# A change to a kernel

A Trainium2 kernel in Tile for eight cores. Each change is traced through the code before it is run; then its result is given, and at the end why.

## The inputs

From the reference program:

~~~python
D_MODEL = 1024
BATCH = 1
SEQ = 256
DEPTH = 1
DEC_BATCH = 1
DEC_SEQ = 256
PAST_LEN = 128
H_GDN = 8
DK_GDN = 128
DV_GDN = 128
W_GDN = H_GDN * DV_GDN
CONV_K = 5
CHUNK = 64
H_MLA = 8
Q_LORA = 384
KV_LORA = 256
D_NOPE = 128
D_ROPE = 64
D_V_MLA = 128
W_MLA = H_MLA * D_V_MLA
ROPE_THETA = 10000.0
Q_BLOCK = 128
H_MEM = 4
D_MEM = 128
W_MEM = H_MEM * D_MEM
N_MEM = 256
N_BRANCH = 3
EPS = 1e-6
W_QKV = H_GDN * (2 * DK_GDN + DV_GDN)
SPLIT_SIZES = (W_QKV, 4 * H_GDN, W_GDN, Q_LORA, KV_LORA + D_ROPE, W_MLA, W_MEM, W_MEM, N_BRANCH * D_MODEL)
D_IN = sum(SPLIT_SIZES)
kernel_name = "hybrid_gdn_mla_memory_encoder"
_drawn_inputs = setup_float32
def setup_float32(seed: int = 0) -> dict:
    key = jax.random.key(0)
    ks = jax.random.split(key, 24)
    f32 = jnp.float32
    def nrm(k, shape, fan_in):
        return jax.random.normal(k, shape, f32) * fan_in ** -0.5
    def gain(k, shape):
        return 1.0 + 0.02 * jax.random.normal(k, shape, f32)
    dt = jnp.exp(jax.random.uniform(ks[6], (DEPTH, 2, H_GDN), f32, math.log(1e-3), math.log(0.1)))
    return {
        "x_prompt": jax.random.normal(ks[0], (BATCH, SEQ, D_MODEL), f32),
        "x_sample": jax.random.normal(ks[1], (DEC_BATCH, DEC_SEQ, D_MODEL), f32),
        "mem_prompt": jax.random.normal(ks[2], (BATCH, N_MEM, D_MODEL), f32),
        "mem_sample": jax.random.normal(ks[3], (DEC_BATCH, N_MEM, D_MODEL), f32),
        "attn_norm_gain": gain(ks[4], (DEPTH, D_MODEL)),
        "w_in": nrm(ks[5], (DEPTH, D_MODEL, D_IN), D_MODEL),
        "conv_w": nrm(ks[7], (DEPTH, CONV_K, W_QKV), CONV_K),
        "a_log": jnp.log(jax.random.uniform(ks[8], (DEPTH, 2, H_GDN), f32, 1.0, 16.0)),
        "dt_bias": dt + jnp.log(-jnp.expm1(-dt)),
        "gdn_norm_gain": gain(ks[9], (DEPTH, DV_GDN)),
        "q_norm_gain": gain(ks[10], (DEPTH, Q_LORA)),
        "w_q_up": nrm(ks[11], (DEPTH, Q_LORA, H_MLA * (D_NOPE + D_ROPE)), Q_LORA),
        "kv_norm_gain": gain(ks[12], (DEPTH, KV_LORA)),
        "w_kv_up": nrm(ks[13], (DEPTH, KV_LORA, H_MLA * (D_NOPE + D_V_MLA)), KV_LORA),
        "mem_norm_gain": gain(ks[14], (DEPTH, D_MODEL)),
        "w_mem_kv": nrm(ks[15], (DEPTH, D_MODEL, 2 * W_MEM), D_MODEL),
        "w_br_gdn": nrm(ks[16], (DEPTH, W_GDN, D_MODEL), W_GDN),
        "w_br_mla": nrm(ks[17], (DEPTH, W_MLA, D_MODEL), W_MLA),
        "w_br_mem": nrm(ks[18], (DEPTH, W_MEM, D_MODEL), W_MEM),
        "w_out": nrm(ks[19], (DEPTH, D_MODEL, D_MODEL), D_MODEL),
        "final_norm_gain": gain(ks[20], (D_MODEL,)),
    }
def setup_float32(seed=0):
    import zlib
    import numpy as np
    out = dict(_drawn_inputs(seed))
    spreads = {}
    factors = {'attn_norm_gain': 5.648,
     'gdn_norm_gain': 8.0,
     'q_norm_gain': 8.0,
     'kv_norm_gain': 8.0,
     'mem_norm_gain': 8.0,
     'final_norm_gain': 2.947}
    for name, (base, spread) in spreads.items():
        noise = np.random.default_rng([zlib.crc32(name.encode()), seed]).standard_normal(out[name].shape)
        drawn = base * np.exp(spread * noise) if base else spread * noise
        out[name] = __import__('jax').numpy.asarray(drawn.astype(out[name].dtype))
    for name, factor in factors.items():
        out[name] = (out[name] * factor).astype(out[name].dtype)
    return out
def setup_inputs():
    return {k: jnp.asarray(v).astype(jnp.bfloat16) for k, v in setup_float32(0).items()}
~~~

## The kernel

This version passes the check below. Parts that the changes do not touch are left out, as marked.

~~~python
from contextlib import ExitStack
import numpy as np
import ml_dtypes
import concourse.bass as bass
from concourse import mybir
AF = mybir.ActivationFunctionType
OP = mybir.AluOpType
BF = mybir.dt.bfloat16
F16 = mybir.dt.float16
F32 = mybir.dt.float32
U8 = mybir.dt.uint8
RG = [list(range(8))]
EPS = 1e-6
LN_EXP = "natural_log_exp_and_others"
def input_shard_spec():
    ax = ("core_a", "core_b", "hbm")
    return {
        "mem_prompt": (None, ax, None),
        "mem_sample": (None, ax, None),
        "a_log": (None, None, ax),
        "dt_bias": (None, None, ax),
    }
# ... lines 23 to 45 left out
def kernel(tc, ins, outs):
# ... lines 47 to 54 left out
    SYNC = mybir.DependencyInfo(mybir.DependencyClass.Sync, mybir.DependencyReason.SCHED_ONLY)
    NOSYNC = mybir.DependencyInfo(mybir.DependencyClass.NoSync, mybir.DependencyReason.SCHED_ONLY)
    ET = mybir.EngineType
    def after(a, b, how=SYNC):
        tc.add_manual_dep(a.ins, b.ins.name, how, reason="order")
    with tc.sbuf_pool(name="sb", bufs=1) as sb, tc.psum_pool(name="psc", bufs=4) as pc, tc.psum_pool(name="psf", bufs=4) as pf_, \
# ... lines 61 to 64 left out
        def S(shape, dt, name, tag=None, bufs=None):
            if tag is None:
                return sb.tile(shape, dt, name=name)
            return sb.tile(shape, dt, name=name, tag=tag, bufs=bufs)
        def PS(name, dt=F32):
            return pc.tile([128, 512] if dt == F32 else [128, 1024], dt, name=name, tag="ps")
        def PF(name, dt=F32):
            return pf_.tile([128, 512] if dt == F32 else [128, 1024], dt, name=name, tag="pf")
        hist = []
        tanhs = []
        def load(out, in_, dep=None):
            d = nc.sync.dma_start(out=out, in_=in_)
            if dep is not None:
                after(d, dep)
            if len(hist) >= 3:
                after(d, hist[-3])
            hist.append(d)
            return d
        def wcols(name, src, n, off, nk=8, tag=None, dep=None):
            t = S([128, nk, n], BF, name, tag, 1)
            load(t[:], src[:, off].rearrange("(k p) c -> p k c", p=128), dep)
            return t
        def dcol(base, width=128):
            return bass.ds(pid * width + base, width)
        def flat2(ap):
            return ap.rearrange("p s t -> p (s t)")
# ... lines 91 to 139 left out
        ident = cb[:, 0, :]
# ... lines 141 to 167 left out
        def st_sq(t):
            nc.scalar.activation(junk[:], xa[t][:, 0:512], AF.Square, accum_out=ssx[t][:, 0:1])
            nc.vector.tensor_tensor_reduce(out=junkv[:], in0=xa[t][:, 512:1024], in1=xa[t][:, 512:1024], scale=1.0, scalar=0.0,
                                           op0=OP.mult, op1=OP.add, accum_out=ssx[t][:, 1:2])
        def st_add(t):
            nc.vector.tensor_tensor(ssx[t][:, 2:3], ssx[t][:, 0:1], ssx[t][:, 1:2], op=OP.add)
        def st_ln(t):
            nc.scalar.activation(ssx[t][:, 3:4], ssx[t][:, 2:3], AF.Ln, scale=1.0 / 1024, bias=epst[:, 0:1])
            nc.scalar.activation(ssx[t][:, 0:1], ssx[t][:, 3:4], AF.Exp, scale=-0.5)
            nc.gpsimd.tensor_tensor(xg[t][:], xa[t][:, 512:1024], gb[:], op=OP.mult)
        def st_rs(t):
            nc.vector.tensor_scalar(dg[t][:], id16[:], ssx[t][:, 0:1], None, op0=OP.mult)
            for hf in range(2):
                ph = PS(f"ph{t}{hf}")
                ph4 = ph[:].rearrange("p (k t) -> p k t", k=4)
                for k in range(4):
                    src = xa[t][:, k * 128:(k + 1) * 128] if hf == 0 else xg[t][:, k * 128:(k + 1) * 128]
                    nc.tensor.matmul(ph4[:, k, :], src, dg[t][:], start=True, stop=True)
                phs[t, hf] = ph4
        def st_ev(t):
            for hf in range(2):
                dst = hT[:, 4 * hf:4 * hf + 4, t // 2, (t % 2) * 128:(t % 2 + 1) * 128]
                if hf == 0:
                    nc.vector.tensor_tensor(dst, phs[t, 0], cols[:, 0:4].unsqueeze(2).to_broadcast([128, 4, 128]), op=OP.mult)
                else:
                    nc.scalar.copy(dst, phs[t, 1])
        def st_ab(t):
            for k in range(8):
                nc.tensor.matmul(psab[:, t * 32:(t + 1) * 32],
                                 hT[:, k, t // 2, (t % 2) * 128:(t % 2 + 1) * 128], wab[:, k, :],
                                 start=(k == 0), stop=(k == 7))
        wz = S([128, 512], BF, "wz")
        nc.vector.memset(wz[:], 0.0)
        def warm(n):
            psw = PF("psw")
            for _ in range(n):
                nc.tensor.matmul(psw[:], wz[:, 0:128], wz[:], start=True, stop=True)
# ... lines 205 to 229 left out
        st_ev(3)
        def proj(w, ps, by_seq=False):
            if by_seq:
                for s in range(2):
                    for k in range(8):
                        nc.tensor.matmul(ps[:, s * 256:(s + 1) * 256], w[:, k, :], hT[:, k, s, :], start=(k == 0), stop=(k == 7))
            else:
                for k in range(8):
                    nc.tensor.matmul(ps[:], w[:, k, :], flat2(hT[:, k, :, :]), start=(k == 0), stop=(k == 7))
        def projg(w, ps, k0=0):
            for k in range(k0, 8):
                nc.tensor.matmul(ps[:], w[:, k, :], flat2(hT[:, k, :, :]), start=(k == 0), stop=(k == 7))
                if k == 3:
                    yield
# ... lines 244 to 251 left out
        def gather_tok(dst, src):
            with tc.collective(replica_groups=RG, shared_outs=[dst[:]], sems=1) as cc:
                (recv,) = cc.sems
                inc = 0
                for s in range(2):
                    inc += cc.remote_dma_broadcast_einops(
                        dst[:, :, s, :].rearrange("p k (r t) -> p k r t", r=8),
                        src[:, :, s * 32:(s + 1) * 32], remote_sem=recv, repeat="R p k t -> S p k R t")
                cc.wait_inc(recv, inc, acquire=[dst[:]])
        def gather(dst, src, pat="R p f -> S p R f"):
            with tc.collective(replica_groups=RG, shared_outs=[dst[:]], sems=1) as cc:
                (recv,) = cc.sems
                inc = cc.remote_dma_broadcast_einops(dst[:], src, remote_sem=recv, repeat=pat)
                cc.wait_inc(recv, inc, acquire=[dst[:]])
# ... lines 266 to 270 left out
        def preset(l):
            for d in range(2):
                for s in range(2):
                    nc.gpsimd.tensor_copy(Vb[l][d][s][:], idb)
                    if l == 0:
                        nc.gpsimd.tensor_copy(W1[d][s][:], idb)
        def mkdiag(t, eng):
            for j in range(5):
                n = 5 * t + j
                eng.tensor_scalar(diag[:, n, :], ident, cols[:, 22 + n:23 + n], None, op0=OP.mult)
# ... lines 281 to 312 left out
        gpos = S([128, 4, 2], BF, "gpos")
        nc.vector.tensor_tensor(gpos[:], sp[:, :, 0:2], gsf[:, 0, :].unsqueeze(1).to_broadcast([128, 4, 2]), op=OP.mult)
        dgm = S([64, 64], F16, "dgm")
        nc.vector.tensor_scalar(dgm[:], id16[0:64, 0:64], rm[:, 0:1], None, op0=OP.mult)
        hown = S([128, 8, 2, 32], F16, "hown")
        nc.vector.tensor_copy(hown[:], hT[:, :, :, bass.ds(pid_v * 32, 32)])
        act = [None] * 3
        sl_in = {}
        def conv(t):
            p2 = PS(f"cv{t}")
            for j in range(5):
                nc.tensor.matmul(p2[:], diag[:, 5 * t + j, :], xpad[t][:, :, j:j + 256], start=(j == 0), stop=(j == 4))
            th = S([128, 512], F32, f"th{t}", "th", 2)
            i = nc.scalar.activation(th[:], p2[:], AF.Tanh, scale=0.5)
            tanhs.append(i)
            sl_in[t] = (th, p2)
        def silu(t):
            th, p2 = sl_in[t]
            o = S([128, 512], BF, f"sil{t}")
            nc.vector.scalar_tensor_tensor(o[:], th[:], 1.0, p2[:], op0=OP.add, op1=OP.mult)
            act[t] = o
        pq = PF("pq")
        def pqk(a, b):
            for k in range(a, b):
                nc.tensor.matmul(pq[:], wq[:, k, :], flat2(hT[:, k, :, :]), start=(k == 0), stop=(k == 7))
        conv(1)
        psg = PS("psg")
        for s in range(2):
            t0, t1 = 2 * s, 2 * s + 1
            nc.tensor.matmul(psg[:, t0 * 2:t0 * 2 + 1], tri[0], gpos[:, t0, 0:1], start=True, stop=True)
            nc.tensor.matmul(psg[:, t1 * 2:t1 * 2 + 1], tri[0], gpos[:, t1, 0:1], start=True, stop=False)
            nc.tensor.matmul(psg[:, t1 * 2:t1 * 2 + 1], ones, gpos[:, t0, 0:1], start=False, stop=True)
            nc.tensor.matmul(psg[:, t1 * 2 + 1:t1 * 2 + 2], tri[1], gpos[:, t1, 1:2], start=True, stop=True)
            nc.tensor.matmul(psg[:, t0 * 2 + 1:t0 * 2 + 2], tri[1], gpos[:, t0, 1:2], start=True, stop=False)
            nc.tensor.matmul(psg[:, t0 * 2 + 1:t0 * 2 + 2], ones, gpos[:, t1, 1:2], start=False, stop=True)
        gcol = S([128, 8], F32, "gcol")
        nc.vector.tensor_copy(gcol[:], psg[:, 0:8])
        beta = S([128, 4, 2], F32, "beta")
        nc.scalar.activation(beta[:], sp[:, :, 2:4], AF.Exp, scale=-1.0)
        pm = PF("pmem")
        pm8 = pm[:].rearrange("p (k t) -> p k t", k=8)
        for k in range(8):
            nc.tensor.matmul(pm8[:, k, :], memx[:, k * 128:(k + 1) * 128], dgm[:], start=True, stop=True)
        nc.vector.tensor_tensor(mown[:], pm8, cols[:, 8:16].unsqueeze(2).to_broadcast([128, 8, 64]), op=OP.mult)
        gather_tok(memT, mown)
        D = [[None, None], [None, None]]
        def decay(d, s):
            t0, t1 = 2 * s, 2 * s + 1
            g0 = gpos[:, t0, d:d + 1].to_broadcast([128, 128])
            g1 = gpos[:, t1, d:d + 1].to_broadcast([128, 128])
            pd = PS(f"pd{d}{s}")
            ga, gb = (g0, g1) if d == 0 else (g1, g0)
            fa, fb = (0, 2) if d == 0 else (2, 0)
            def sl(n):
                return pd[:, n * 128:(n + 1) * 128]
            nc.tensor.matmul(sl(fa), ga, tri[d], start=True, stop=False)
            nc.tensor.matmul(sl(fa), ident, big[d], start=False, stop=True)
            nc.tensor.matmul(sl(1), ga, ones, start=True, stop=False)
            nc.tensor.matmul(sl(1), gb, tri[d], start=False, stop=True)
            nc.tensor.matmul(sl(fb), ga, ones, start=True, stop=False)
            nc.tensor.matmul(sl(fb), gb, tri[d], start=False, stop=False)
            nc.tensor.matmul(sl(fb), ident, big[d], start=False, stop=True)
            Dt = S([128, 3, 128], BF, f"D{d}{s}")
            lo = 0 if d == 0 else 1
            ca = gcol[:, (t0 if d == 0 else t1) * 2 + d:(t0 if d == 0 else t1) * 2 + d + 1]
            cbb = gcol[:, (t1 if d == 0 else t0) * 2 + d:(t1 if d == 0 else t0) * 2 + d + 1]
            D[d][s] = Dt
            nc.scalar.activation(Dt[:, lo:lo + 2, :].rearrange("p a b -> p (a b)"), pd[:, lo * 128:(lo + 2) * 128], AF.Exp, scale=-1.0, bias=ca)
            nc.scalar.activation(Dt[:, fb, :], sl(fb), AF.Exp, scale=-1.0, bias=cbb)
            D[d][s] = Dt
        decay(0, 0)
        decay(1, 0)
        silu(1)
        kT = act[1]
        sqk = S([128, 512], BF, "sqk")
        nc.vector.tensor_tensor(sqk[:], kT[:], kT[:], op=OP.mult)
        psA = {}
        def gram(s, rhs, nm):
            ps = (PF if nm == "Q" else PS)(f"ps{nm}{s}")
            for j in range(2):
                nc.tensor.matmul(ps[:, j * 256:(j + 1) * 256], kT[:, s * 256 + j * 128:s * 256 + (j + 1) * 128],
                                 rhs[:, s * 256:(s + 1) * 256], start=True, stop=True)
            psA[nm, s] = ps
# ... lines 396 to 404 left out
        ssk = S([128, 4], F32, "ssk")
        nc.vector.tensor_scalar(ssk[:], psk[:, 0:4], 4e-6, None, op0=OP.add)
        rk2 = S([128, 4], F32, "rk2")
        nc.vector.reciprocal(rk2[:], ssk[:])
        nbp = S([128, 4, 2], F32, "nbp")
        nc.vector.scalar_tensor_tensor(nbp[:], beta[:], -1.0, rk2[:].unsqueeze(2).to_broadcast([128, 4, 2]), op0=OP.mult, op1=OP.mult)
        NT = [S([128, 2, 3, 128], BF, f"NT{d}") for d in range(2)]
        PT = [S([128, 2, 3, 128], BF, f"PT{d}") for d in range(2)]
        Ab = [S([128, 256], BF, f"Ab{s}") for s in range(2)]
        Qb = [S([128, 4, 128], BF, f"Qb{s}") for s in range(2)]
        def blk(d, s, j):
            return NT[d][:, s, 2 * j, :]
        def msk(d, l):
            return masks[:, d, l, :].unsqueeze(1).to_broadcast([128, 2, 128])
        def p2(ps, h=0):
            return ps[:, h * 256:(h + 1) * 256].rearrange("p (a b) -> p a b", a=2)
        pipes = [(s, d) for s in range(2) for d in range(2)]
        Tc, TTc = {}, {}
        pv = PF("pv")
        def nt(s):
            for d in range(2):
                for j in range(2):
                    nc.vector.scalar_tensor_tensor(
                        NT[d][:, s, 2 * j, :], psA["A", s][:, 384 * j:384 * j + 128], nbp[:, 2 * s + j, d:d + 1],
                        D[d][s][:, 2 * j, :], op0=OP.mult, op1=OP.mult)
            nc.scalar.copy(Ab[s][:], psA["A", s][:, 128:384])
        def lev0(s):
            pus = []
            for d in range(2):
                pu = PS(f"pu0{d}{s}")
                for j in range(2):
                    nc.tensor.matmul(p2(pu)[:, j, :], blk(d, s, j), ident, start=True, stop=True)
                pus.append(pu)
            for d in range(2):
                nc.vector.copy_predicated(W1[d][s][:], msk(1 - d, 0), NT[d][:, s, 0:3:2, :])
                Tc[s, d], TTc[s, d] = Vb[0][d][s], W1[d][s]
            r = None
            for d in range(2):
                r = nc.vector.copy_predicated(Vb[0][d][s][:], msk(d, 0), p2(pus[d]))
            return r
        def levU(l, s):
            for d in range(2):
                pu = PS(f"pu{l}{d}{s}")
                for j in range(2):
                    nc.tensor.matmul(p2(pu)[:, j, :], blk(d, s, j), Tc[s, d][:, j, :], start=True, stop=True)
                nc.vector.copy_predicated(Vb[l][d][s][:], msk(d, l), p2(pu))
        def vhalf(h):
            for k in range(4 * h, 4 * h + 4):
                nc.tensor.matmul(pv[:], wv[:, k, :], flat2(hT[:, k, :, :]), start=(k == 0), stop=(k == 7))
        nt(0)
        lev0(0)
        pqk(4, 8)
        nc.scalar.copy(xpad[0][:, :, 2:258], pq[:].rearrange("p (s t) -> p s t", s=2))
        nt(1)
        vhalf(0)
        levU(1, 0)
        vhalf(1)
        v0i = lev0(1)
        nc.scalar.copy(xpad[2][:, :, 2:258], pv[:].rearrange("p (s t) -> p s t", s=2))
        nc.gpsimd.tensor_copy(pair[:], cb[:, 8, :])
        sqs = S([128, 4], F32, "sqs")
        nc.gpsimd.tensor_tensor(sqs[:], ssk[:], half[:], op=OP.pow)
        def offdiag(s):
            for d in range(2):
                nc.gpsimd.tensor_tensor(NT[d][:, s, 1, :], Ab[s][:, d * 128:(d + 1) * 128], D[d][s][:, 1, :], op=OP.mult)
        def pscore(s):
            nc.scalar.copy(Qb[s][:].rearrange("p a b -> p (a b)"), psA["Q", s][:])
        def pscore2(s):
            for d in range(2):
                a, n = (0, 0) if d == 0 else (2, 1)
                nc.gpsimd.tensor_tensor(PT[d][:, s, n:n + 2, :], Qb[s][:, a:a + 2, :], D[d][s][:, n:n + 2, :], op=OP.mult)
                a, n = (3, 2) if d == 0 else (0, 0)
                nc.gpsimd.tensor_tensor(PT[d][:, s, n, :], Qb[s][:, a, :], D[d][s][:, n, :], op=OP.mult)
        for l in range(4, 7):
            preset(l)
        offdiag(0)
        offdiag(1)
        lat = S([128, 384], F16, "lat")
        latT = S([128, 6, 2, 256], F16, "latT")
        lown = S([128, 6, 64], F16, "lown")
        def lat_head():
            psl = PF("psl")
            for k in range(8):
                nc.tensor.matmul(psl[0:64, 0:384], flat2(hown[:, k, :, :]), wlat[:, k, 0:384], start=(k == 0), stop=(k == 7))
                nc.tensor.matmul(psl[64:128, 0:320], flat2(hown[:, k, :, :]), wlat[:, k, 384:704], start=(k == 0), stop=(k == 7))
            sql = S([128, 2], F32, "sql")
            lo, hi = slice(0, 64), slice(64, 128)
            nc.scalar.activation(junk[lo, 0:384], psl[lo, 0:384], AF.Square, accum_out=sql[lo, 0:1])
            nc.scalar.activation(junk[hi, 0:256], psl[hi, 0:256], AF.Square, scale=(384.0 / 256.0) ** 0.5, accum_out=sql[hi, 0:1])
            nc.vector.tensor_scalar(sql[:, 1:2], sql[:, 0:1], 1.0 / 384.0, EPS, op0=OP.mult, op1=OP.add)
            rl = S([128, 1], F32, "rl")
            nc.gpsimd.tensor_tensor(rl[:], sql[:, 1:2], mhalf[:, 0:1], op=OP.pow)
            kr = S([128, 2, 64], F32, "kr")
            nc.vector.tensor_tensor(kr[hi, 0, :], psl[hi, 256:320], tokt[hi, 0:64], op=OP.mult)
            nc.vector.tensor_tensor(kr[hi, 1, 0:32], psl[hi, 288:320], tokt[hi, 64:96], op=OP.mult)
            nc.vector.tensor_tensor(kr[hi, 1, 32:64], psl[hi, 256:288], tokt[hi, 96:128], op=OP.mult)
            nc.vector.tensor_tensor(lat[hi, 256:384].rearrange("p (a b) -> p a b", a=2), kr[hi, 0:1, :].to_broadcast([64, 2, 64]),
                                    kr[hi, 1:2, :].to_broadcast([64, 2, 64]), op=OP.add)
            R["lat"] = (psl, rl)
        def lat_mid():
            psl, rl = R["lat"]
            lo, hi = slice(0, 64), slice(64, 128)
            nc.scalar.activation(lat[lo, :], psl[lo, 0:384], AF.Copy, scale=rl[lo, 0:1])
            nc.scalar.activation(lat[hi, 0:256], psl[hi, 0:256], AF.Copy, scale=rl[hi, 0:1])
        def lat_tail():
            pslt = PF("pslt", F16)
            pslt6 = pslt[:, 0:384].rearrange("p (k j t) -> p k j t", k=3, j=2)
            for k in range(3):
                nc.tensor.transpose(pslt[:, k * 128:(k + 1) * 128], lat[:, k * 128:(k + 1) * 128], id16[:])
            nc.vector.tensor_tensor(lown[:, 0:3, :], pslt6[:, :, 0, :], cols[:, 16:19].unsqueeze(2).to_broadcast([128, 3, 64]), op=OP.mult)
            nc.vector.tensor_tensor(lown[:, 3:5, :], pslt6[:, 0:2, 1, :], cols[:, 19:21].unsqueeze(2).to_broadcast([128, 2, 64]), op=OP.mult)
            li_ = nc.vector.tensor_copy(lown[:, 5, :], pslt6[:, 2, 1, :])
            late_loads(li_)
            gather_tok(latT, lown)
        wmk = wmv = wbm = wbe = wbg = None
        xm = S([128, 2, 256], BF, "xm", "xa1", 1)
        fg = S([128, 256], BF, "fg", "xa0", 1)
        def late_loads(dep):
# ... lines 523 to 530 left out
            for q in range(4):
                ps_, qs_ = slice(32 * q, 32 * q + 32), slice(256 * q, 256 * q + 256)
                nc.sync.dma_start(out=xm[ps_, 0, :], in_=ins["x_prompt"][0, bass.ds(pid * 32, 32), qs_])
                nc.sync.dma_start(out=xm[ps_, 1, :], in_=ins["x_sample"][0, bass.ds(pid * 32, 32), qs_])
                nc.sync.dma_start(out=fg[ps_, :], in_=ins["final_norm_gain"][qs_].unsqueeze(0).to_broadcast([32, 256]))
        wout = S([128, 8, 1024], BF, "wout")
        wov = ins["w_out"][0].rearrange("(k p) c -> p k c", p=128)
        def load_wout():
            for r in range(4):
                load(wout[:, 2 * r:2 * r + 2, :], wov[:, 2 * r:2 * r + 2, :], R["g"] if r == 0 else None)
        def p4(ps):
            return ps[:].rearrange("p (a b) -> p a b", a=4)
        def silu2(ps, name):
            th = S([128, 512], F32, name + "t", "th", 2)
            tanhs.append(nc.scalar.activation(th[:], ps[:], AF.Tanh, scale=0.5))
            R[name] = (th, ps)
        def silu2b(name):
            th, ps = R[name]
            o = S([128, 512], BF, name)
            nc.vector.scalar_tensor_tensor(o[:], th[:], 1.0, ps[:], op0=OP.add, op1=OP.mult)
            return o
        R = {}
        zg = S([128, 512], BF, "zg")
        ggh = S([128, 1], F32, "ggh")
        tg = [S([128, 512], F32, f"tg{b}") for b in range(3)]
        oma = S([128, 8, 512], BF, "oma", "oma", 1)
        oea = S([128, 8, 256], BF, "oea", "dgo", 1)
        m12 = S([128, 512], F32, "m12", "mf", 3)
        sel_t = nc.tensor.snap(pid_t % 2) if hasattr(nc.tensor, "snap") else pid_t % 2
        def f_z():
            ps = PF("pzg")
            yield from projg(wzg, ps)
            silu2(ps, "zg0")
            yield
            ps = PF("pzm")
            yield from projg(wzm, ps)
            zg0 = silu2b("zg0")
            nc.vector.tensor_scalar(ggh[:], cols[:, 21:22], -0.5, None, op0=OP.mult)
            nc.vector.tensor_scalar(zg[:], zg0[:], ggh[:, 0:1], None, op0=OP.mult)
            silu2(ps, "zm")
            yield
            R["zm"] = silu2b("zm")
        def gmm(b, h):
            gpart(b, 4 * h, 4 * h + 4)
        def gpart(b, k0, k1):
            if k0 == 0:
                R["pg", b] = PF(f"pg{b}")
            ps = R["pg", b]
            for k in range(k0, k1):
                m = nc.tensor.matmul(ps[:], wg[b][:, k, :], flat2(hT[:, k, :, :]), start=(k == 0), stop=(k == 7))
                if (b, k) == (1, 0):
                    R["g"] = m
                    load_wout()
        def gtanh(b):
            tanhs.append(nc.scalar.activation(tg[b][:], R["pg", b][:], AF.Tanh, scale=0.5))
        def smax(name):
            ps, scale = R[name]
            mx = S([128, 2], F32, name + "m")
            nc.vector.reduce_max(mx[:], ps[:].rearrange("p (a b) -> p a b", a=2), axis=mybir.AxisListType.X)
            nb = S([128, 2], F32, name + "n")
            nc.vector.tensor_scalar(nb[:], mx[:], -scale, None, op0=OP.mult)
            R[name] = (ps, scale, nb)
        def sexp(name):
            ps, scale, nb = R[name]
            sm = S([128, 2], F32, name + "s")
            p = S([128, 2, 256], BF, name + "p")
            for t in range(2):
                tanhs.append(nc.scalar.activation(p[:, t, :], ps[:, t * 256:(t + 1) * 256], AF.Exp, scale=scale, bias=nb[:, t:t + 1], accum_out=sm[:, t:t + 1]))
            R[name] = (p, sm)
        def snorm(name):
            p, sm = R[name]
            rs = S([128, 2], F32, name + "r")
            nc.vector.tensor_scalar(sm[:], sm[:], 2.0, None, op0=OP.mult)
            nc.vector.reciprocal(rs[:], sm[:])
            for t in range(2):
                nc.vector.tensor_scalar(p[:, t, :], p[:, t, :], rs[:, t:t + 1], None, op0=OP.mult)
        def stransp(name, copy=True):
            p, _ = R[name]
            pst_ = PF(name + "P", BF)
            for kk in range(2):
                for t in range(2):
                    nc.tensor.transpose(pst_[:, kk * 256 + t * 128:kk * 256 + (t + 1) * 128], p[:, t, kk * 128:(kk + 1) * 128], ident)
            R[name + "P"] = pst_
            if copy:
                scopy(name)
        def scopy(name, cp=nc.vector.tensor_copy):
            pst_ = R[name + "P"]
            pT = S([128, 2, 256], BF, name + "T")
            cp(pT[:].rearrange("p a b -> p (a b)"), pst_[:, 0:512])
            R[name + "T"] = pT
        def lt(k):
            return flat2(latT[:, k, :, :])
        def f_mla_up():
# ... lines 624 to 626 left out
            vm = S([128, 4, 128], BF, "vm")
            pkn = PF("pkn")
            for k in range(2):
                R["up"] = nc.tensor.matmul(pkn[:], wkvup[:, k, 0:128], lt(3 + k), start=(k == 0), stop=(k == 1))
            nc.scalar.copy(kn[:], pkn[:])
            pqn = PF("pqn")
            for k in range(3):
                nc.tensor.matmul(pqn[:], wqup[:, k, 0:128], lt(k), start=(k == 0), stop=(k == 2))
            nc.scalar.copy(qn[:], pqn[:])
            yield
            pqp = PF("pqp")
            for k in range(3):
                nc.tensor.matmul(pqp[:], wqup[:, k, 128:256], lt(k), start=(k == 0), stop=(k == 2))
            nc.vector.tensor_tensor(qp[:].rearrange("p (s t) -> p s t", s=2), pqp[:].rearrange("p (s t) -> p s t", s=2),
                                    qcs[:].unsqueeze(1).to_broadcast([128, 2, 256]), op=OP.mult)
            pvm = PF("pvm")
            for t in range(4):
                for k in range(2):
# ... lines 645 to 649 left out
        def score(s):
            pss = PF(f"pss{s}")
            for t in range(2):
                o = pss[:, t * 256:(t + 1) * 256]
                qs = slice(s * 256 + t * 128, s * 256 + (t + 1) * 128)
                nc.tensor.matmul(o, R["qn"][:, qs], R["kn"][:, s * 256:(s + 1) * 256], start=True, stop=False)
                nc.tensor.matmul(o, R["qp"][:, qs], latT[:, 5, s, :], start=False, stop=True)
            R[f"sm{s}"] = (pss, 192.0 ** -0.5)
        def omul():
            pom = PF("pom")
            for s in range(2):
                for kk in range(2):
                    nc.tensor.matmul(pom[:, s * 256:(s + 1) * 256], R["vm"][:, 2 * s + kk, :], R[f"sm{s}T"][:, kk, :], start=(kk == 0), stop=(kk == 1))
            R["pom"] = pom
        def omul2():
            pom = R["pom"]
            om = S([128, 512], BF, "om")
            nc.vector.tensor_tensor(om[:], pom[:], R["zm"][:], op=OP.mult)
            gather(oma, om[:])
        def f_qx():
            pqm, pze = PF("pqm"), PF("pze")
            for k in range(8):
                nc.tensor.matmul(pqm[:, 0:256], wqm[:, k, :], hT[:, k, bass.ds(sel_t, 1), :], start=(k == 0), stop=(k == 7))
            qx = S([128, 256], F16, "qx")
            nc.scalar.copy(qx[:], pqm[:, 0:256])
            yield
            for k in range(8):
# ... lines 677 to 679 left out
            ze = S([128, 256], BF, "ze")
            nc.vector.scalar_tensor_tensor(ze[:], zet[:], 1.0, pze[:, 0:256], op0=OP.add, op1=OP.mult)
            R.update(qx=qx, ze=ze)
            yield
        def f_kx():
            pmk, pmv = PF("pmk"), PF("pmv")
            for k in range(8):
                nc.tensor.matmul(pmk[:, 0:256], wmk[:, k, :], memT[:, k, bass.ds(sel_t, 1), :], start=(k == 0), stop=(k == 7))
            kx, vx = S([128, 256], F16, "kx"), S([128, 2, 128], BF, "vx")
            nc.scalar.copy(kx[:], pmk[:, 0:256])
            yield
            for t in range(2):
# ... lines 692 to 698 left out
        def scorex():
            psx = PF("psx")
            for t in range(2):
                nc.tensor.matmul(psx[:, t * 256:(t + 1) * 256], R["qx"][:, t * 128:(t + 1) * 128], R["kx"][:], start=True, stop=True)
            R["smx"] = (psx, 128.0 ** -0.5)
        def oemul():
            poe = PF("poe")
            for kk in range(2):
                nc.tensor.matmul(poe[:, 0:256], R["vx"][:, kk, :], R["smxT"][:, kk, :], start=(kk == 0), stop=(kk == 1))
            oe = S([128, 256], BF, "oe")
            nc.vector.tensor_tensor(oe[:], poe[:, 0:256], R["ze"][:], op=OP.mult)
            R["oe"] = oe
        def f_br():
            pbm = PF("pbm")
            for r in range(8):
                nc.tensor.matmul(pbm[:], wbm[:, r, :], oma[:, r, :], start=(r == 0), stop=(r == 7))
                if r == 3:
                    yield
            m1 = S([128, 512], F32, "m1", "mf", 3)
            nc.vector.scalar_tensor_tensor(m1[:], tg[1][:], 1.0, pbm[:], op0=OP.add, op1=OP.mult)
            yield
            pbe = PF("pbe")
            for s in range(2):
                for m in range(4):
                    nc.tensor.matmul(pbe[:, s * 256:(s + 1) * 256], wbe[:, m, :], oea[:, 2 * m + s, :], start=(m == 0), stop=(m == 3))
            m2 = S([128, 512], F32, "m2", "mf", 3)
            nc.vector.scalar_tensor_tensor(m2[:], tg[2][:], 1.0, pbe[:], op0=OP.add, op1=OP.mult)
            nc.vector.tensor_tensor(m12[:], m1[:], m2[:], op=OP.add)
            yield
        def chain():
            yield from f_z()
            yield from f_qx()
            yield from f_mla_up()
            yield from f_kx()
            yield from f_br()
        def mid(l):
            if l == 2:
                conv_q(4, 5)
                F(1)
            elif l == 3:
                F(1)
            elif l == 4:
                smax("sm0")
                smax("sm1")
                F(1)
            elif l == 5:
                gtanh(1)
                snorm("sm0")
                snorm("sm1")
                F(1)
            else:
                omul()
                silu_v()
                snorm("smx")
                gmm(2, 1)
        def post(l):
            if l == 1:
                pass
            elif l == 2:
                tanh_q()
                F(2)
            elif l == 3:
                score(0)
                score(1)
            elif l == 4:
                sexp("sm0")
                sexp("sm1")
                gmm(1, 0)
                gmm(1, 1)
            elif l == 5:
                stransp("sm0")
                scorex()
                stransp("sm1")
                smax("smx")
                tanh_v()
                sexp("smx")
                gmm(2, 0)
            else:
                stransp("smx")
                omul2()
                gtanh(2)
                nc.scalar.preload_act_table_set(LN_EXP)
        fillers = chain()
        def F(n=1):
            for _ in range(n):
                next(fillers, None)
        def conv_v():
            acc = [S([128, 2, 256], F32, f"cva{j}", "mf", 3) for j in range(2)]
            pr = S([128, 2, 256], F32, "cvp", "mf", 3)
            for j in range(5):
                w = cols[:, 32 + j:33 + j].unsqueeze(2).to_broadcast([128, 2, 256])
                nc.gpsimd.tensor_tensor((pr if j else acc[0])[:], xpad[2][:, :, j:j + 256], w, op=OP.mult)
                if j:
                    nc.gpsimd.tensor_tensor(acc[j % 2][:], acc[(j + 1) % 2][:], pr[:], op=OP.add)
            R["cv"] = acc[0]
        def tanh_v():
            a = R["cv"][:].rearrange("p s t -> p (s t)")
            th = S([128, 512], F32, "th2", "th", 2)
            thi = nc.scalar.activation(th[:], a, AF.Tanh, scale=0.5)
            tanhs.append(thi)
            R["tv"] = (th, a)
        def silu_v():
            th, a = R["tv"]
            act[2] = S([128, 512], BF, "sil2")
            nc.vector.scalar_tensor_tensor(act[2][:], th[:], 1.0, a, op0=OP.add, op1=OP.mult)
        accq = S([128, 2, 256], F32, "accq")
        def conv_q(a, b):
            for j in range(a, b):
                w = cols[:, 22 + j:23 + j]
                if j == 0:
                    nc.vector.tensor_scalar(accq[:], xpad[0][:, :, 0:256], w, None, op0=OP.mult)
                else:
                    nc.vector.scalar_tensor_tensor(accq[:], xpad[0][:, :, j:j + 256], w, accq[:], op0=OP.mult, op1=OP.add)
        def tanh_q():
            th = S([128, 512], F32, "th0", "th", 2)
            tanhs.append(nc.scalar.activation(th[:], flat2(accq[:]), AF.Tanh, scale=0.5))
            o = S([128, 512], BF, "sil0")
            nc.vector.scalar_tensor_tensor(o[:], th[:], 1.0, flat2(accq[:]), op0=OP.add, op1=OP.mult)
            act[0] = o
        for l in range(1, 7):
            if l > 1:
                levU(l, 0)
            if l == 1:
                lat_head()
            else:
                levU(l, 1)
                mid(l)
            for (s, d) in pipes:
                if l == 1 and (s, d) == (1, 0):
                    levU(1, 1)
                    F(1)
                V = Vb[l][d][s]
                pt = PS(f"pt{l}{d}{s}")
                TTo = TTc[s, d]
                for j in range(2):
                    nc.tensor.matmul(p2(pt, 0)[:, j, :], V[:, j, :], TTo[:, j, :], start=True, stop=True)
                if l < 6:
                    for j in range(2):
                        nc.tensor.matmul(p2(pt, 1)[:, j, :], TTo[:, j, :], V[:, j, :], start=True, stop=True)
                    n = S([128, 2, 2, 128], BF, f"T{l}{d}{s}", f"T{d}{s}", 2)
                    nc.scalar.copy(n[:].rearrange("p a b c -> p (a b c)"), pt[:])
                    TTc[s, d], Tc[s, d] = n[:, 0], n[:, 1]
                else:
                    n = S([128, 2, 128], BF, f"T{l}{d}{s}")
                    nc.scalar.copy(n[:], p2(pt))
                    TTc[s, d] = n
            if l == 1:
                lat_mid()
                conv_q(0, 4)
                F(2)
                lat_tail()
            if l == 3:
                F(1)
                gram(0, act[0], "Q")
                gram(1, act[0], "Q")
                pscore(0)
                pscore(1)
                conv_v()
                pscore2(0)
                pscore2(1)
                sqq = S([128, 512], BF, "sqq")
                nc.gpsimd.tensor_tensor(sqq[:], act[0][:], act[0][:], op=OP.mult)
            if l == 6:
                psv = PF("psv", BF)
                psv4 = psv[:, 0:512].rearrange("p (a b) -> p a b", a=4)
                for t in range(4):
                    nc.tensor.transpose(psv4[:, t, :], act[2][:, t * 128:(t + 1) * 128], ident)
                sqh = S([128, 4], F32, "sqh")
                nc.vector.tensor_scalar(sqh[:], sqs[:], 0.5, None, op0=OP.mult)
                vt = S([128, 4, 128], BF, "vt")
                nc.vector.tensor_tensor(vt[:], psv4, sqh[:].unsqueeze(2).to_broadcast([128, 4, 128]), op=OP.mult)
            post(l)
        nbf = nbp[:].rearrange("p t d -> p (t d)")
        ya, rb, yb = {}, {}, {}
        for s in range(2):
            py = PS(f"py{s}")
            for d in range(2):
                nc.tensor.matmul(py[:, d * 128:(d + 1) * 128], TTc[s, d][:, d, :], vt[:, 2 * s + d, :], start=True, stop=True)
            ya[s] = S([128, 2, 128], BF, f"ya{s}")
            nc.vector.tensor_tensor(ya[s][:], p2(py), nbf[:, 4 * s:4 * s + 4:3].unsqueeze(2).to_broadcast([128, 2, 128]), op=OP.mult)
        gpart(0, 0, 2)
        for s in range(2):
            pr = PS(f"pr{s}")
            for d in (1, 0):
                nc.tensor.matmul(pr[:, (1 - d) * 128:(2 - d) * 128], NT[d][:, s, 1, :], ya[s][:, d, :], start=True, stop=True)
            rb[s] = S([128, 2, 128], BF, f"rb{s}")
            nc.vector.tensor_tensor(rb[s][:], p2(pr), vt[:, 2 * s:2 * s + 2, :], op=OP.add)
        gpart(0, 2, 4)
        oemul()
        for s in range(2):
            py2 = PS(f"py2{s}")
            for d in (1, 0):
                nc.tensor.matmul(py2[:, (1 - d) * 128:(2 - d) * 128], TTc[s, d][:, 1 - d, :], rb[s][:, 1 - d, :], start=True, stop=True)
            yb[s] = S([128, 2, 128], BF, f"yb{s}")
            nc.vector.tensor_tensor(yb[s][:], p2(py2), nbf[:, 4 * s + 1:4 * s + 3].unsqueeze(2).to_broadcast([128, 2, 128]), op=OP.mult)
        gpart(0, 4, 6)
        sq_, rr = [slice(0, 256), slice(256, 512)], [0, 1]
        poTs = []
        for s in range(2):
            poT = PS(f"poT{s}")
            o0, o1 = poT[:, 0:128], poT[:, 128:256]
            nc.tensor.matmul(o0, ya[s][:, 0, :], PT[0][:, s, 0, :], start=True, stop=False)
            nc.tensor.matmul(o0, ya[s][:, 1, :], PT[1][:, s, 1, :], start=False, stop=False)
            nc.tensor.matmul(o0, yb[s][:, 0, :], PT[1][:, s, 0, :], start=False, stop=True)
            nc.tensor.matmul(o1, ya[s][:, 1, :], PT[1][:, s, 2, :], start=True, stop=False)
            nc.tensor.matmul(o1, ya[s][:, 0, :], PT[0][:, s, 1, :], start=False, stop=False)
            nc.tensor.matmul(o1, yb[s][:, 1, :], PT[0][:, s, 2, :], start=False, stop=True)
            poTs.append(poT)
        og = S([128, 2, 256], BF, "og")
        sqo = S([128, 512], BF, "sqo")
        lno = S([128, 512], F32, "lno", "mf", 3)
        rno = S([128, 512], BF, "rno")
        rz = S([128, 512], BF, "rz")
        psos = [PF("pso0"), PF("pso1")]
        for q in rr:
            nc.scalar.activation(sqo[:, sq_[q]], poTs[q][:, 0:256], AF.Square)
            nc.tensor.matmul(psos[q][:, 0:256], cb[:, 6, :], sqq[:, sq_[q]], start=True, stop=False)
        gpart(0, 6, 8)
        for q in rr:
            nc.tensor.matmul(psos[q][:, 0:256], ones_o, sqo[:, sq_[q]], start=False, stop=True)
        for q in rr:
            li = nc.scalar.activation(lno[:, sq_[q]], psos[q][:, 0:256], AF.Ln, scale=1.0, bias=epst[:, 1:2])
            rni = nc.scalar.activation(rno[:, sq_[q]], lno[:, sq_[q]], AF.Exp, scale=-0.5)
            nc.vector.tensor_tensor(rz[:, sq_[q]], rno[:, sq_[q]], zg[:, sq_[q]], op=OP.mult)
            nc.vector.tensor_tensor(og[:, q, :], poTs[q][:, 0:256], rz[:, sq_[q]], op=OP.mult)
        nc.scalar.activation(tg[0][:], R["pg", 0][:], AF.Exp, scale=-1.0)
        nc.scalar.activation(tg[0][:], tg[0][:], AF.Ln, scale=1.0, bias=1.0)
        nc.scalar.activation(tg[0][:], tg[0][:], AF.Exp, scale=-1.0)
        oga = S([128, 2, 8, 256], BF, "oga", "g8", 1)
        order.close()
        oe = R["oe"]
        with tc.collective(replica_groups=RG, shared_outs=[oea[:], oga[:, 0], oga[:, 1]], sems=3) as cc:
            inc_e = cc.remote_dma_broadcast_einops(oea[:], oe[:], remote_sem=cc.sems[2], repeat="R p f -> S p R f")
            incs = [cc.remote_dma_broadcast_einops(oga[:, q], og[:, q, :], remote_sem=cc.sems[q], repeat="R p f -> S p R f") for q in rr]
            cc.wait_inc(cc.sems[2], inc_e, acquire=[oea[:]])
            for q in rr:
                cc.wait_inc(cc.sems[q], incs[q], acquire=[oga[:, q]])
        F(100)
        m0 = S([128, 512], F32, "m0", "mf", 3)
        mg = S([128, 2, 8, 32], BF, "mg")
        mT = S([128, 2, 8, 32], BF, "mT")
        for q in rr:
            pbg = PS(f"pbg{q}")
            for r in range(8):
                nc.tensor.matmul(pbg[:, 0:256], wbg[:, r, :], oga[:, q, r, :], start=(r == 0), stop=(r == 7))
            nc.vector.scalar_tensor_tensor(m0[:, sq_[q]], tg[0][:, sq_[q]], 2.0, pbg[:, 0:256], op0=OP.mult, op1=OP.mult)
            nc.vector.tensor_tensor(mg[:, q, :, :].rearrange("p r t -> p (r t)"), m0[:, sq_[q]], m12[:, sq_[q]], op=OP.add)
            with tc.collective(replica_groups=RG, shared_outs=[mT[:, q]], sems=1) as cc:
                inc = cc.remote_dma_broadcast_einops(mT[:, q], mg[:, q], remote_sem=cc.sems[0], rearrange="R p S t -> S p R t")
                cc.wait_inc(cc.sems[0], inc, acquire=[mT[:, q]])
        y = S([128, 2, 256], F32, "y", "oma", 1)
        yo = S([128, 2, 256], BF, "yo", "xa2", 1)
        ya_ = S([128, 2, 8, 256], BF, "yall", "big", 1)
        sty = S([128, 2, 3], F32, "sty")
        warm(3)
        for q in rr:
            pf = PS(f"pf{q}")
            for r in range(8):
                for c in range(4):
                    nc.tensor.matmul(pf[32 * c:32 * c + 32, 0:256], mT[:, q, r, :], wout[:, r, c * 256:(c + 1) * 256],
                                     start=(r == 0), stop=(r == 7))
            nc.vector.scalar_tensor_tensor(y[:, q, :], pf[:, 0:256], 0.5, xm[:, q, :], op0=OP.mult, op1=OP.add)
            sqi = nc.vector.tensor_tensor_reduce(out=junkv[:, 0:256], in0=y[:, q, :], in1=y[:, q, :], scale=1.0, scalar=0.0,
                                           op0=OP.mult, op1=OP.add, accum_out=sty[:, q, 0:1])
        for q in rr:
            pss_ = PS(f"pssy{q}")
            nc.tensor.matmul(pss_[:, 0:1], pair[:], sty[:, q, 0:1], start=True, stop=True)
            nc.scalar.activation(sty[:, q, 1:2], pss_[:, 0:1], AF.Ln, scale=1.0 / 1024, bias=epst[:, 0:1])
            nc.scalar.activation(sty[:, q, 2:3], sty[:, q, 1:2], AF.Exp, scale=-0.5)
            yoi = nc.vector.scalar_tensor_tensor(yo[:, q, :], y[:, q, :], sty[:, q, 2:3], fg[:], op0=OP.mult, op1=OP.mult)
            if q == 0:
# ... lines 970 to 980 left out
~~~

## The check

Each version is built for the chip and then run in the instruction-level simulator with its race detector on. The run must end, and the outputs must be finite and agree with the reference within bounds. A version can fail by a data race, a semaphore race, a deadlock, NaN or inf, wrong values, a read of memory that it has not written, or a refusal by the build. The simulator fills memory that was never written with NaN and refuses most reads of bytes that still belong to an earlier tile. Tile gives a tile its slot at its first write; tiles of one tag take their slots in the order in which the code first writes them, while other ready work may be reordered; a deadlock over slots is found when the kernel is built.

## Change 1, to the kernel above

~~~diff
--- before.py
+++ after.py
@@ -464,6 +464,9 @@
         nc.gpsimd.tensor_copy(pair[:], cb[:, 8, :])
         sqs = S([128, 4], F32, "sqs")
         nc.gpsimd.tensor_tensor(sqs[:], ssk[:], half[:], op=OP.pow)
+        sqh = S([128, 4], F32, "sqh")
+        nc.gpsimd.tensor_scalar(sqh[:], sqs[:], 0.5, None, op0=OP.mult)
+        vt = S([128, 4, 128], BF, "vt")
         def offdiag(s):
             for d in range(2):
                 nc.gpsimd.tensor_tensor(NT[d][:, s, 1, :], Ab[s][:, d * 128:(d + 1) * 128], D[d][s][:, 1, :], op=OP.mult)
@@ -742,15 +745,22 @@
                 smax("sm1")
                 F(1)
             elif l == 5:
-                gtanh(1)
+                tanh_v()
+                silu_v()
                 snorm("sm0")
                 snorm("sm1")
                 F(1)
             else:
                 omul()
-                silu_v()
+                gmm(2, 1)
+                psv = PF("psv", BF)
+                psv4 = psv[:, 0:512].rearrange("p (a b) -> p a b", a=4)
+                for t in range(4):
+                    nc.tensor.transpose(psv4[:, t, :], act[2][:, t * 128:(t + 1) * 128], ident)
+                for t in range(4):
+                    nc.scalar.activation(vt[:, t, :], psv4[:, t, :], AF.Copy, scale=sqh[:, t:t + 1])
+                omul2()
                 snorm("smx")
-                gmm(2, 1)
         def post(l):
             if l == 1:
                 pass
@@ -770,12 +780,11 @@
                 scorex()
                 stransp("sm1")
                 smax("smx")
-                tanh_v()
+                gtanh(1)
                 sexp("smx")
                 gmm(2, 0)
             else:
-                stransp("smx")
-                omul2()
+                stransp("smx", False)
                 gtanh(2)
                 nc.scalar.preload_act_table_set(LN_EXP)
         fillers = chain()
@@ -800,7 +809,7 @@
         def silu_v():
             th, a = R["tv"]
             act[2] = S([128, 512], BF, "sil2")
-            nc.vector.scalar_tensor_tensor(act[2][:], th[:], 1.0, a, op0=OP.add, op1=OP.mult)
+            nc.gpsimd.scalar_tensor_tensor(act[2][:], th[:], 1.0, a, op0=OP.add, op1=OP.mult)
         accq = S([128, 2, 256], F32, "accq")
         def conv_q(a, b):
             for j in range(a, b):
@@ -858,15 +867,6 @@
                 pscore2(1)
                 sqq = S([128, 512], BF, "sqq")
                 nc.gpsimd.tensor_tensor(sqq[:], act[0][:], act[0][:], op=OP.mult)
-            if l == 6:
-                psv = PF("psv", BF)
-                psv4 = psv[:, 0:512].rearrange("p (a b) -> p a b", a=4)
-                for t in range(4):
-                    nc.tensor.transpose(psv4[:, t, :], act[2][:, t * 128:(t + 1) * 128], ident)
-                sqh = S([128, 4], F32, "sqh")
-                nc.vector.tensor_scalar(sqh[:], sqs[:], 0.5, None, op0=OP.mult)
-                vt = S([128, 4, 128], BF, "vt")
-                nc.vector.tensor_tensor(vt[:], psv4, sqh[:].unsqueeze(2).to_broadcast([128, 4, 128]), op=OP.mult)
             post(l)
         nbf = nbp[:].rearrange("p t d -> p (t d)")
         ya, rb, yb = {}, {}, {}
@@ -877,6 +877,7 @@
             ya[s] = S([128, 2, 128], BF, f"ya{s}")
             nc.vector.tensor_tensor(ya[s][:], p2(py), nbf[:, 4 * s:4 * s + 4:3].unsqueeze(2).to_broadcast([128, 2, 128]), op=OP.mult)
         gpart(0, 0, 2)
+        scopy("smx", nc.scalar.copy)
         for s in range(2):
             pr = PS(f"pr{s}")
             for d in (1, 0):
@@ -884,13 +885,13 @@
             rb[s] = S([128, 2, 128], BF, f"rb{s}")
             nc.vector.tensor_tensor(rb[s][:], p2(pr), vt[:, 2 * s:2 * s + 2, :], op=OP.add)
         gpart(0, 2, 4)
-        oemul()
         for s in range(2):
             py2 = PS(f"py2{s}")
             for d in (1, 0):
                 nc.tensor.matmul(py2[:, (1 - d) * 128:(2 - d) * 128], TTc[s, d][:, 1 - d, :], rb[s][:, 1 - d, :], start=True, stop=True)
             yb[s] = S([128, 2, 128], BF, f"yb{s}")
             nc.vector.tensor_tensor(yb[s][:], p2(py2), nbf[:, 4 * s + 1:4 * s + 3].unsqueeze(2).to_broadcast([128, 2, 128]), op=OP.mult)
+        oemul()
         gpart(0, 4, 6)
         sq_, rr = [slice(0, 256), slice(256, 512)], [0, 1]
         poTs = []
@@ -921,7 +922,8 @@
             rni = nc.scalar.activation(rno[:, sq_[q]], lno[:, sq_[q]], AF.Exp, scale=-0.5)
             nc.vector.tensor_tensor(rz[:, sq_[q]], rno[:, sq_[q]], zg[:, sq_[q]], op=OP.mult)
             nc.vector.tensor_tensor(og[:, q, :], poTs[q][:, 0:256], rz[:, sq_[q]], op=OP.mult)
-        nc.scalar.activation(tg[0][:], R["pg", 0][:], AF.Exp, scale=-1.0)
+        nc.vector.tensor_scalar(tg[0][:], R["pg", 0][:], -40.0, None, op0=OP.max)
+        nc.scalar.activation(tg[0][:], tg[0][:], AF.Exp, scale=-1.0)
         nc.scalar.activation(tg[0][:], tg[0][:], AF.Ln, scale=1.0, bias=1.0)
         nc.scalar.activation(tg[0][:], tg[0][:], AF.Exp, scale=-1.0)
         oga = S([128, 2, 8, 256], BF, "oga", "g8", 1)
~~~

### Trace

1. The hunks in order.
 - `sqh` moves up to just after `sqs`, its multiply goes from vector to gpsimd, and `vt` is declared there.
 - `mid(5)`: `gtanh(1)` out, `tanh_v()` and `silu_v()` in.
 - `mid(6)`: `silu_v()` out. `gmm(2, 1)` now comes right after `omul()`, then PF tile `psv`, four transposes, four scalar Copy activations into `vt`, `omul2()` and `snorm("smx")`.
 - `post(5)`: `tanh_v()` becomes `gtanh(1)`. `post(6)`: `stransp("smx", False)`, and `omul2()` is removed.
 - `silu_v` goes from vector to gpsimd.
 - The old `if l == 6` block is removed.
 - `scopy("smx", nc.scalar.copy)` is added after `gpart(0, 0, 2)`, and `oemul()` moves behind the `yb` loop.
 - `tg[0]` gets a vector max with -40 before its first Exp, which now runs in place.

2. `sqh`. Are its operands written and legal? `sqs` is written by `nc.gpsimd.tensor_tensor(sqs[:], ssk[:], half[:], op=OP.pow)` one line above. Both are SBUF F32 [128,4], so GpSimd's lack of a PSUM port is not touched. The Trainium skill's GPSIMD page warns that consecutive Pool instructions are no barrier between Q7 cores. Here each core reads only its own partitions, and Tile tracks the write and read anyway. The value is still 0.5 * sqs.

3. `vt`. Names first: `sqh` and `vt` are locals of `kernel`, assigned before `mid` is called, so the closure finds them. `vt` has no shared tag and gets its first write in `mid(6)`. The loop writes t = 0, 1, 2, 3, covering [128,4,128] in full. For t = 3, `vt[:, 3, :]` takes `psv4[:, 3, :]` scaled by `sqh[:, 3:4]`, the same product as the old broadcast. Reading bf16 PSUM on ScalarE is legal by the skill's PSUM page, and `lat_mid` has the same Copy with a per-partition F32 scale. The readers, `py` and `rb`, come after the loop over `l`. `psv4` has no other printed reader.

4. `tanh_v` at l = 5. Is `R["cv"]` ready? `conv_v()` runs in the `if l == 3` block and ends with j = 4 writing `acc[4 % 2]` = `acc[0]`, which is `R["cv"]`. So it precedes l = 5. Tag "mf" holds cva0, cvp and cva1 in three slots. The next first writes under that tag are `lno` and then the tiles of `f_br`, all after `silu_v`. Tag "th" with 2 slots: `th0` is consumed inside `tanh_q`, and `th2` is consumed by `silu_v` in the next call. Both releases precede any later taker.

5. `silu_v` on gpsimd. Operands: `th` is SBUF F32, `a` is a view of an SBUF F32 tile, the output is SBUF bf16, and the scalar is an immediate 1.0. No PSUM operand exists here, unlike `silu`, whose input is `p2`. Would the build reject `scalar_tensor_tensor` on Pool? The printed gpsimd work is `tensor_tensor`, `tensor_copy` and now `tensor_scalar`, and `conv_v` even splits multiply and add. The Trainium skill does not say whether Pool has this form, so this stays an open risk. Its neighbours on gpsimd, the `conv_v`, `pscore2` and `sqq` work, wait on nothing that comes later.

6. PF slots (tag "pf", 4). The live tiles are counted at each acquire.
 - `F` call 9 at l = 4 reaches `f_kx`, taking `pmk`, if the unseen tail of `f_mla_up` yields once. `post(4)` takes `pg1`. Call 10 at l = 5 takes `pmv`.
 - `post(5)`: `sm0P`, `psx`, `sm1P`. `pg1` now lives until `gtanh(1)` here. At `sm1P` the tiles with readers still ahead are `pg1` and `psx`; `sm0P` was copied inside its own `stransp`. Three in all.
 - `pg2` comes after `gtanh(1)` and `sexp("smx")`, which are the last readers of `pg1` and `psx`.
 - `mid(6)`: `pom`, then `psv`. Live: `pg2`, `pom`, `psv` = 3. `omul2` frees `pom`, and the four activations free `psv`.
 - `post(6)`: `smxP` with `pg2` = 2. `gtanh(2)` frees `pg2`.
 - Tail: `pg0` is taken with `smxP` held, and `scopy` then frees `smxP`. `poe` is consumed in `oemul`. `pso0` and `pso1` sit beside `pg0` = 3.
 No acquire needs a release that stands later in the code, so no cycle over slots forms. The `ps` tag order is unchanged.

7. Removed lines and their order. `omul2` needs `R["pom"]` from `omul()` above it and `R["zm"]` from filler call 5; both exist. It calls `gather(oma, om[:])` once, as before, with its own semaphore and `wait_inc`. `oma` is the first tile under tag "oma", so remote writes cannot hit an earlier owner; `y` takes that slot much later. `oma` is read in `f_br`, through `F(100)`, after the gather.

8. `smx`. `sexp` in `post(5)` writes `p` and `sm`, `snorm` in `mid(6)` normalises, and `stransp("smx", False)` transposes afterwards and stores `R["smxP"]`. `scopy("smx", nc.scalar.copy)` calls `cp(out, in)` and sets `R["smxT"]`. `oemul` now runs after that, and it still runs before `oe = R["oe"]`. The Copy follows the `LN_EXP` preload; the skill's ScalarE page puts copy in every set, so no garbage lookup arises.

9. `gtanh(1)` later: `gmm(1, 1)` finished `pg1` in `post(4)`, and `tg[1]` is read only in `f_br`. The accumulation groups of `pg1`, `pg2` and `psv` each have a bank of their own, so one group's clearing start flag cannot disturb another. `gmm(2, 1)` merely continues k = 4..7 of `pg2`.

10. The clamp. `R["pg", 0]` is complete after `gpart(0, 6, 8)`. VectorE has a single PSUM input and writes F32 SBUF. At the bound, exp(40) is about 2.4e17, finite in fp32, and the result is about 4e-18, so values change by nothing visible. The in-place Exp uses identical ranges.

11. Weighing. Every moved read has its writer before it under the same name, slots close at three of four in the tail, and values are algebraically the same. The riskiest new access is the early `th2`/`R["cv"]` read, closed by `conv_v()` at l = 3. What remains is the Pool form of `scalar_tensor_tensor`, for which no printed line shows a refusal. The likely outcome is a pass; the next likely is a build refusal at that instruction.

Verdict before the run: it passes the check (chance of passing: 66 in 100).

### Result

The version was refused by the build.

~~~text
ValueError: I-1078: Engine Pool is invalid for TensorScalarPtr instruction. Must be DVE. A scalar_tensor_tensor runs only on the Vector engine (DVE), and the compiler refuses the program. Use nc.vector.scalar_tensor_tensor
~~~

## Trying a fix

Step 5 of the trace already named this instruction as an open build risk. I-1078 belongs to the `nc.gpsimd.scalar_tensor_tensor` line in `silu_v`, the only printed use of that form on Pool. The build calls it TensorScalarPtr and accepts it on the Vector engine only. That one line needs a legal engine.

~~~diff
--- before.py
+++ after.py
@@ -810,5 +810,5 @@
             th, a = R["tv"]
             act[2] = S([128, 512], BF, "sil2")
-            nc.gpsimd.scalar_tensor_tensor(act[2][:], th[:], 1.0, a, op0=OP.add, op1=OP.mult)
+            nc.vector.scalar_tensor_tensor(act[2][:], th[:], 1.0, a, op0=OP.add, op1=OP.mult)
         accq = S([128, 2, 256], F32, "accq")
         def conv_q(a, b):
~~~

The Vector engine takes this form with the same SBUF operands in the version before the change, and the early call in `mid(5)` stays. No tile or slot is added. The PF count peaks at three of four by the trace, and `th2` is read right after its write. A second refusal could hide behind the first, such as the Pool `tensor_scalar` for `sqh`, but its scalar is an immediate. A pass is likely. Chance of passing: 85 in 100.

The patched version passed the check.

The run confirms that the Vector engine form builds and that the rest of the change, the Pool `tensor_scalar` for `sqh` with its immediate included, passes the check; it was not run on a chip. The patch cures the fault and adds no wait beyond what the data needs. It gives up one part of the change, the move of the `silu_v` arithmetic to gpsimd. No other printed place needs mending.

## Why change 1 failed

The message supplies the rule: a `scalar_tensor_tensor` runs only on the Vector engine. The operands play no part, since all are in SBUF, with legal dtypes and an immediate scalar; the engine alone decides. Before the change `silu_v` issued this line on `nc.vector`, as every other printed `scalar_tensor_tensor` still does, and that protected it.

On a chip. The build refuses this version, so no program exists and nothing reaches a chip.

The trace in hindsight. Step 5 went wrong. It reached the right line and asked the right question, "Would the build reject `scalar_tensor_tensor` on Pool?", but settled only the placement of the operands and left the form itself "an open risk". Step 11 then ranked that risk below a pass.

The trace assumed that a missing refusal in the printed lines counted toward legality. The code leaned the other way: each printed `scalar_tensor_tensor` outside the change is on `nc.vector`, and `conv_v` on gpsimd writes its multiply and add as separate `tensor_tensor` calls. Step 5 noticed that split without drawing the inference. This is a strong hint, not proof.

Step 5 also counted "now `tensor_scalar`" among the gpsimd work. The change itself adds that call, so before the run it was no precedent for what Pool accepts. The patched version keeps it on gpsimd and passes, so that form was legal and step 2 came to the right end. That result does not carry over to `scalar_tensor_tensor`: each form has to be accepted on its own.

To carry over. When a change moves an instruction to another engine, check that this engine accepts that very instruction, apart from its operands. If the passing kernel never issues it there and splits the same kind of arithmetic into simpler calls, weigh a refusal by the build heavily.
